# A change to a kernel

A Trainium2 kernel in raw Bass. Each change is traced through the code before it is run; then its result is given, and at the end why.

## The inputs

From the reference program:

~~~python
D_MODEL = 1024
BATCH = 1
SEQ = 512
DEPTH = 2
MIX_WIDTH = D_MODEL
ATTN_HEAD_DIM = 128
ATTN_HEADS = (MIX_WIDTH // 2) // ATTN_HEAD_DIM
ATTN_WIDTH = ATTN_HEADS * ATTN_HEAD_DIM
IDX_HEADS = 8
IDX_HEAD_DIM = 64
TOPK_MAX = 256
LRU_WIDTH = MIX_WIDTH - ATTN_WIDTH
LRU_BLOCKS = 8
LRU_BLOCK = LRU_WIDTH // LRU_BLOCKS
CONV_WIDTH = 4
LRU_C = 8.0
D_FF = 4 * D_MODEL
ROPE_THETA = 10000.0
Q_BLOCK = 128
LN_EPS = 1e-5
N_MOD = 6
SPLIT_SIZES = (ATTN_WIDTH, ATTN_WIDTH, ATTN_WIDTH,
               IDX_HEADS * IDX_HEAD_DIM, IDX_HEAD_DIM, IDX_HEADS,
               LRU_WIDTH, LRU_WIDTH)
IN_COLS = sum(SPLIT_SIZES)
kernel_name = "hymba_dsa_rglru_deepnorm_adaln"
~~~

The reference program's inputs, by name, type and shape:

~~~text
x: float32 [1, 512, 1024]
c: float32 [1, 1024]
positions: int32 [1, 512]
w_mod: float32 [2, 1024, 6144]
b_mod: float32 [2, 6144]
w_in: float32 [2, 1024, 3144]
conv_w: float32 [2, 4, 512]
conv_b: float32 [2, 512]
w_gate_a: float32 [2, 8, 64, 64]
b_gate_a: float32 [2, 512]
w_gate_x: float32 [2, 8, 64, 64]
b_gate_x: float32 [2, 512]
lru_lambda: float32 [2, 512]
g_attn_out: float32 [2, 512]
g_lru_out: float32 [2, 512]
w_out: float32 [2, 1024, 1024]
ln1_g: float32 [2, 1024]
ln1_b: float32 [2, 1024]
w_up: float32 [2, 1024, 4096]
w_down: float32 [2, 4096, 1024]
ln2_g: float32 [2, 1024]
ln2_b: float32 [2, 1024]
~~~

## The kernel

This version passes the check below. Parts that the changes do not touch are left out, as marked.

~~~python
import numpy as np
import concourse.bass as bass
from concourse import mybir
from contextlib import ExitStack
F32 = mybir.dt.float32
F32R = mybir.dt.float32r
I32 = mybir.dt.int32
ALU = mybir.AluOpType
ACT = mybir.ActivationFunctionType
AX_X = mybir.AxisListType.X
P = 128
DEPTH, D, T, DFF = 2, 1024, 512, 4096
DK = D // P
TT = T // P
HEADS, DH = 4, 128
IDX_HEADS, IDX_DH = 8, 64
TOPK = min(256, T // 4)
AW = HEADS * DH
LW = D - AW
LT = LW // P
CONV = 4
LRU_C = 8.0
LN_EPS = 1e-5
ALPHA = (2.0 * DEPTH) ** 0.25
# ... lines 25 to 30 left out
for _name, _n in (("q", AW), ("k", AW), ("v", AW), ("qi", IDX_HEADS * IDX_DH), ("kiwi", IDX_DH + IDX_HEADS),
                  ("xr", LW), ("yg", LW)):
    COL[_name] = _at
    _at += _n
KIWI = IDX_DH + IDX_HEADS
PRE = ["qi", "xr", "v", "k", "q", "yg", "out0", "out1"]
CHUNK = ["up0", "up1", "down0", "down1"]
NC = DFF // D
# ... lines 39 to 44 stand in the diff
_at = 0
for _name, _n in (("b_mod", 6 * DK), ("conv_w", CONV * LT), ("conv_b", LT), ("b_gate_a", LT), ("b_gate_x", LT),
                  ("lru_lambda", LT), ("g_attn_out", HEADS), ("g_lru_out", LT), ("ln1_g", DK), ("ln1_b", DK),
                  ("ln2_g", DK), ("ln2_b", DK)):
# ... lines 49 to 58 left out
UNITS = [(i, h) for i in range(TT) for h in range(HEADS)]
IDX = [(i, h) for i in range(1, TT) for h in range(IDX_HEADS)]
_pre = {b: [n + str(b) for n in PRE[:6]] for b in range(4)}
# ... lines 62 to 65 left out
for _b in range(4):
    _pre[_b] += [f"out0{_b}"]
_pre[4] = (["kiwi", "wi"] + [f"vt{m}" for m in range(HEADS)] + [f"gr{m}" for m in range(LT)] +
# ... lines 69 to 74 left out
for _b in range(4):
    _chunk[4 + _b] = [f"up1{_b}", f"down1{_b}"]
_post = {b: [] for b in range(8)}
_post[4], _post[5] = ["sums_b", "rb_b"], ["mb_b"]
def uses_before(b, name, l, c=None):
    per = len(_pre[b]) + NC * len(_chunk[b]) + len(_post[b])
    if c is not None:
        return l * per + c * len(_chunk[b]) + (len(_pre[b]) + _chunk[b].index(name) + 1)
# ... lines 83 to 88 stand in the diff
    return l * GROUPS + c * len(CHUNK) + (len(PRE) + CHUNK.index(name))
def bank_set(name):
    return 4 if name in ("out1", "up1", "down1") else 0
ACC_AT = {1: 0, 2: 2 * P, 3: 5 * P}
def trunk_kernel(nc, A, out):
    ctx = ExitStack()
    with ctx:
# ... lines 96 to 101 left out
        def sb(name, shape, dt=F32, at=None):
            n = 4 * int(np.prod(shape[1:]))
            return nc.alloc_sbuf_tensor_at(name, shape, dt, offset=place(n) if at is None else at)
        K2 = 4 * T
        x = sb("resid", [P, DK, T])
        a_at = place(16 * K2)
        a_hi = sb("a_hi", [P, DK, T], F32R, a_at)
        a_lo = sb("a_lo", [P, DK, T], F32R, a_at + 8 * K2)
        th = sb("lru_root", [P, LT, T], F32, a_at)
        gi = sb("lru_gate", [P, LT, T], F32, a_at + 4 * K2)
        lru_a = sb("lru_a", [P, LT, T], F32, a_at + 8 * K2)
        sq_l = sb("lru_sq", [P, LT, T], F32, a_at + 12 * K2)
        mod_rows = sb("mod_rows", [P, T], F32, a_at)
        ys = sb("y_out", [P, TT, D], F32, a_at)
        g_last = sb("g_last", [P, D], F32, a_at + 8 * K2)
        b_last = sb("b_last", [P, D], F32, a_at + 10 * K2)
        b_at = place(16 * K2)
        b_hi = sb("b_hi", [P, DK, T], F32R, b_at)
        b_lo = sb("b_lo", [P, DK, T], F32R, b_at + 8 * K2)
        qi = sb("qi_rot", [P, 4, T], F32, b_at)
        ao = sb("attn_out", [P, HEADS, T], F32, b_at)
        q = sb("q_rot", [P, HEADS, T], F32, b_at + 4 * K2)
        k = sb("k_rot", [P, HEADS, T], F32, b_at + 8 * K2)
        v = sb("v_tok", [P, TT, AW], F32, b_at + 12 * K2)
        xs = sb("x_in", [P, TT, D], F32, b_at)
        raw = sb("w_raw", [P, PAIRS, 2, T])
        w_hi = sb("w_hi", [P, PAIRS, 2, T], F32R)
        w_lo_at = place(8 * K2)
        w_lo = sb("w_lo", [P, PAIRS, 2, T], F32R, w_lo_at)
        kiwi_raw = sb("kiwi_raw", [P, DK, KIWI], F32, b_at + 12 * K2)
        kiwi_hi = sb("kiwi_hi", [P, DK, KIWI], F32R, b_at + 12 * K2 + 4 * DK * KIWI)
        kiwi_lo = sb("kiwi_lo", [P, DK, KIWI], F32R, b_at + 12 * K2 + 8 * DK * KIWI)
        mod_at = place(MR * 8 * DK * P)
        mod_raw = sb("mod_raw", [P, MR, DK, 2 * P], F32, mod_at)
        first_mod = [sb(f"first_mod{n}", [P, DK, 2 * P], F32, at) for n, at in enumerate(
            [mod_at, mod_at + 4 * K2, a_at, a_at + 4 * K2, a_at + 8 * K2, a_at + 12 * K2, w_lo_at, w_lo_at + 4 * K2])]
        ki_a = sb("ki_even", [P, T])
        ki_b = sb("ki_odd", [P, T])
        xr_at = place(4 * LT * (T + CONV - 1))
        xr = sb("xr", [P, LT, T + CONV - 1], F32, xr_at)
        probs = sb("probs", [P, 4, T], F32, xr_at)
        ln_sq = sb("ln_sq", [P, 2, T], F32, xr_at)
        xc_at = place(4 * K2)
        xc = sb("xc", [P, LT, T], F32, xc_at)
        yg_at = place(4 * K2)
        yg = sb("gelu_gate", [P, LT, T], F32, yg_at)
        ang = sb("angles", [P, 4, T], F32, yg_at)
        cos_m, sin_m, cos_i, sin_i = (sb(n, [P, T]) for n in ("cos_m", "sin_m", "cos_i", "sin_i"))
# ... lines 150 to 152 left out
        ln_q = sb("ln_q", [P, T], F32, acc_at + K2)
        causal = sb("causal", [P, TT * P])
        full_at = place(2 * K2)
        rel = sb("idx_rel", [P, 2, T], F32, full_at)
        probs_t = sb("probs_t", [P, 2, T], F32, full_at)
        full = sb("unsplit", [P, 2, T], F32, full_at)
        diag = sb("diag", [P, TT, P], F32, full_at)
# ... lines 160 to 167 stand in the diff
        pos = sb("positions_b", [P, T], I32, rope_at)
        turns_i = sb("turns_i", [P, T], I32, rope_at + K2)
        posf = sb("positions_f", [P, T], F32, rope_at + 2 * K2)
        stage = sb("vec_rows", [P, DEPTH, P], F32, full_at)
        blk = sb("gate_blocks", [P, 2, LT, P])
        vecs = sb("vecs", [P, DEPTH, P])
        vec = sb("vec", [P, NV])
        ident = sb("ident", [P, P])
# ... lines 176 to 185 left out
        wi = sb("wi", [P, TT, IDX_HEADS])
# ... lines 187 to 191 left out
        spt = sb("spt", [P, 4, DEPTH, LT])
        mx, negm, rsum, rinv = (small[:, n, :] for n in range(4))
        banks = [ctx.enter_context(nc.psum_tensor(f"bank{b}", [P, T], F32)) for b in range(8)]
        def sem(name):
            return ctx.enter_context(nc.semaphore(name))
        full_s = [sem(f"bank_full{b}") for b in range(8)]
        free_s = [sem(f"bank_free{b}") for b in range(8)]
        raw_in = [sem(f"raw_in{s}") for s in range(PAIRS)]
        kiwi_in, kiwi_hi_s, kiwi_lo_s = sem("kiwi_in"), sem("kiwi_hi_done"), sem("kiwi_lo_done")
        hi_split, lo_split = sem("hi_split"), sem("lo_split")
# ... lines 202 to 214 left out
        rope_done = sem("rope_done")
# ... lines 216 to 239 left out
            def settle(self):
                if self.n:
                    self.eng.wait_ge(self.s, self.n)
# ... lines 243 to 261 left out
        def pair_views(name, p):
# ... lines 263 to 265 left out
            for s in range(2):
                for head in range(2):
                    src = raw[:, p, s, :].rearrange("p (m head half d) -> p head m half d", m=4, head=2, half=2)[:, head]
                    hi, lo = (w[:, p, s, :].rearrange("p (m half head d) -> p head m half d", m=4, head=2, half=2)[:, head]
# ... lines 270 to 277 left out
        def _(sp):
# ... lines 279 to 285 left out
            def load_pair(src, l, name, p, c=None):
                g = group_at(name, l, c)
                sp.wait_ge(lo_split, g * PAIRS + (p + 1))
# ... lines 289 to 317 left out
            sp.wait_ge(full_s[7], uses_before(7, "up13", DEPTH - 1, NC - 1) + 1)
            for dst, name in ((g_last, "ln2_g"), (b_last, "ln2_b")):
                sp.dma_start(dst[:, :], A[name][DEPTH - 1:DEPTH, :].broadcast_to([P, D])).then_inc(gb_in, 16)
# ... lines 321 to 330 left out
        def _(pool):
            gp = nc.gpsimd
            gp.memset(ident[:, :], 0.0).then_inc(p_const, 1)
# ... lines 334 to 346 left out
            gp.memset(ki_a[:, :], 0.0).then_inc(p_const, 1)
            gp.memset(ki_b[:, :], 0.0).then_inc(p_const, 1)
# ... lines 349 to 388 left out
        def _(pe):
            mm = nc.tensor.matmul
            def turn(dst, src, idn):
                return nc.tensor.transpose(dst, src, idn)
# ... lines 393 to 410 left out
            def turn_x():
                pe.wait_ge(p_in_x, 16 * TT)
                for m in range(DK):
                    if m >= 4:
                        pe.wait_ge(p_act, m - 4 + 2)
                    for n in range(TT):
                        last = turn(banks[m % 4][:, n * P:(n + 1) * P], xs[:, n, m * P:(m + 1) * P], ident[:, :])
# ... lines 418 to 425 left out
            for count, n in enumerate(FIRST_SUMMED):
                summed_pair(2 * n, first_mod[n], count + 1)
            def late_mod(l, n):
                if n == 0:
                    pe.wait_ge(free_s[7], uses_before(7, "out13", l))
                    pe.wait_ge(mods_out, l * (NC + 1) + 1)
                pe.wait_ge(mod_in[n % MR], l * (16 * MOD_PAIRS // MR) + 16 * (n // MR + 1))
                row = n // 2
                for kk in range(DK):
                    at = kk % QUADS * QUAD
                    o = banks[7][at:at + MOD_ROWS, n % 2 * 2 * P:(n % 2 + 1) * 2 * P]
# ... lines 437 to 443 stand in the diff
                    parts = [(p, [(p, s, m) for s in range(2) for m in range(4)]) for p in range(PAIRS // 2)]
                    parts.append((PAIRS - 1, [(p, s, m) for m in range(4) for p in range(PAIRS // 2, PAIRS) for s in range(2)]))
# ... lines 446 to 456 stand in the diff
                        if p == 0 and s == 0:
                            pe.wait_ge(free_s[set_ + m], uses_before(set_ + m, f"{name}{m}", l, c))
                            if m == 3 and mods_before is not None:
                                pe.wait_ge(mods_out, mods_before)
                        wh, wl = (w[:, p, s, m * P:(m + 1) * P] for w in (w_hi, w_lo))
                        o = banks[set_ + m][:, :]
                        first, fin = p == 0 and s == 0, p == PAIRS - 1 and s == 1
                        mm(o, wh, hi[:, kk, :], start=first, stop=False)
                        mm(o, wh, lo[:, kk, :], start=False, stop=False)
                        last = mm(o, wl, hi[:, kk, :], start=False, stop=fin)
                        if fin:
                            last.then_inc(full_s[set_ + m], 1)
                        elif p < PAIRS - 1 and s == 1 and m == 3:
                            last.then_inc(pair_used, 1)
            def a_ready(base):
                def wait(kk, n):
                    pe.wait_ge(a_lo_s, base + (2 + kk + 1))
                return wait
            def nothing(kk, n):
# ... lines 476 to 480 left out
            def idx_scores(i, l, heads=range(IDX_HEADS)):
                for h in heads:
                    u = IDX.index((i, h))
                    b = 5 + u % 2
                    pe.wait_ge(rope_done, l * 13 + 5)
                    pe.wait_ge(free_s[b], uses_before(b, f"idx{u}", l))
                    mm(banks[b][:, 0:(i + 1) * P], qi[:, h // 2, i * P:(i + 1) * P],
                       (ki_b if h % 2 else ki_a)[:, 0:(i + 1) * P], start=True, stop=True).then_inc(full_s[b], 1)
# ... lines 489 to 496 left out
            def turn_left():
                for b in range(4):
                    pe.wait_ge(free_s[b], uses_before(b, f"down0{b}", DEPTH - 1, NC - 1) + 1)
                for n in range(TT):
                    turn_y(n, n, range(4)).then_inc(y_turned[n], 1)
            def last_norm(l, n):
# ... lines 503 to 512 left out
                for b in (5, 6):
                    pe.wait_ge(free_s[b], uses_before(b, f"down1{b - 4}", l, NC - 1) + 1)
# ... lines 515 to 549 left out
            def layer(l):
                def turn_mods():
                    pe.wait_ge(mod_rows_s, l + 1)
                    pe.sem_inc(turns_begun, 1)
                    for t in range(TT):
# ... lines 555 to 561 stand in the diff
                for kk in range(DK):
                    o = banks[4][0:KIWI, :]
                    mm(o, kiwi_hi[:, kk, :], a_hi[:, kk, :], start=(kk == 0), stop=False)
# ... lines 565 to 595 stand in the diff
                    pe.wait_ge(conv_done, l * LT + (m + 1))
                    for g, (b, name) in enumerate(((4, f"gr{m}"), (5, f"gi{m}"))):
                        pe.wait_ge(free_s[b], uses_before(b, name, l))
                        mm(banks[b][:, :], blk[:, g, m, :], xc[:, m, :], start=True, stop=True).then_inc(full_s[b], 1)
# ... lines 600 to 605 left out
                def turned(u):
# ... lines 607 to 610 left out
                    for j in range(i + 1):
                        last = turn(banks[b][:, j * P:(j + 1) * P], probs[:, u % 4, j * P:(j + 1) * P], ident[:, :])
                    last.then_inc(full_s[b], 1)
                def values(u):
# ... lines 615 to 622 left out
                    last.then_inc(full_s[b] if h == HEADS - 1 else pv_done, 1)
                late_mod(l, 12)
                pe.wait_ge(rope_done, l * 13 + 13)
                pe.wait_ge(free_s[4], uses_before(4, f"vt{HEADS - 1}", l) + 1)
                scores(0)
                scores(1)
                for u in range(len(UNITS)):
                    if u + 2 < len(UNITS):
                        scores(u + 2)
                    if u in (3, 6, 9):
                        late_mod(l, 12 + u // 3)
# ... lines 634 to 645 left out
                for i in range(TT):
                    pe.wait_ge(free_s[i % 2], uses_before(i % 2, f"o{i}", l) + 1)
                    for h in range(HEADS):
                        last = mm(banks[5][:, i:i + 1], sq_a[:, i, h * P:(h + 1) * P], ones_d[:, 0:1],
                                  start=(h == 0), stop=(h == HEADS - 1))
                last.then_inc(full_s[5], 1)
                for n, (b, name, src) in enumerate(((4, "lrb", diag_l), (5, "arb", diag_a))):
                    pe.wait_ge(diag_done, l * 4 + (n + 1))
                    spread(b, name, l, src)
                group("out0", l, b_hi, b_lo, b_ready(l * (5 * DK)), order=OUT_ORDER)
                turn_mods()
                group("out1", l, b_hi, b_lo, nothing, order=OUT_ORDER, mods_before=l * (NC + 1) + 2, spaced=True)
                layer_norm(l, "", l * 2 + 1)
                def chunk(l, c, last):
                    group("up0", l, a_hi, a_lo, a_ready(l * 2 * DK + DK), c)
                    group("up1", l, a_hi, a_lo, nothing, c)
                    group("down0", l, b_hi, b_lo, b_ready(l * (5 * DK) + DK + c * DK), c)
                    if l < DEPTH - 1:
                        pe.wait_ge(free_s[7], uses_before(7, "down13", l, c))
# ... lines 665 to 671 stand in the diff
                    layer_norm(l, "_b", l * 2 + 2)
                else:
                    last_norm(l, l * 2 + 2)
            layers(pe, layer)
        @block.scalar
        def _(act):
            af = nc.scalar.activation
# ... lines 679 to 689 left out
            for l in range(DEPTH):
                n = P if l == 0 else NV
                last = af(vecs[:, l, 0:n], banks[4][:, l * P:l * P + n], ACT.Copy)
            last.then_inc(p_act, 1)
            act.wait_ge(p_act, 1)
            af(csil[:, :], vecs[:, 0, NV:P], ACT.Sigmoid).then_inc(p_sin, 1)
            at, n = VEC["lru_lambda"]
            af(spt[:, 0, :, :], vecs[:, :, at:at + n], ACT.Abs).then_inc(p_sin, 1)
            act.wait_ge(p_sin, 2)
            af(spt[:, 0, :, :], spt[:, 0, :, :], ACT.Exp, scale=-1.0).then_inc(p_sin, 1)
            for m in range(DK):
                act.wait_ge(p_pe, m + 2)
                af(x[:, m, :], banks[m % 4][:, :], ACT.Copy).then_inc(p_act, 1)
            act.wait_ge(p_ang, 1)
            for dst, src in ((sin_m, 0), (sin_i, 1), (cos_m, 2), (cos_i, 3)):
                af(dst[:, :], ang[:, src, :], ACT.Sin).then_inc(p_sin, 1)
            def split_hi(name, l, p, c=None):
                g = group_at(name, l, c)
                act.wait_ge(raw_in[p], 16 * (g + 1))
                if p < PAIRS - 1:
                    act.wait_ge(pair_used, g * (PAIRS - 1) + (p + 1))
# ... lines 711 to 722 left out
            def a_tile(l, blk, kk):
# ... lines 724 to 727 left out
                if kk:
                    af(full[:, kk % 2, :], x[:, kk, :], ACT.Identity, bias=b, scale=g)
                af(a_hi[:, kk, :], x[:, kk, :], ACT.Identity, bias=b, scale=g).then_inc(a_hi_s, 1)
            def scale_residual(blk):
                for kk in range(DK):
                    af(x[:, kk, :], x[:, kk, :], ACT.Identity, bias=gains[:, 4 * blk + 3, kk:kk + 1],
                       scale=gains[:, 4 * blk + 2, kk:kk + 1]).then_inc(x_scaled, 1)
            def slot(l, nxt, takeout, c=None, nc_=None):
                for p in range(PAIRS - 1):
                    split_hi(nxt, l, p, c if nc_ is None else nc_)
                takeout()
                split_hi(nxt, l, PAIRS - 1, c if nc_ is None else nc_)
            def ln_squares(l, base, ms, name, c=None):
                for m in ms:
# ... lines 742 to 745 left out
                    af(ln_sq[:, m % 2, :] if m else ln_q[:, :], x[:, m, :], ACT.Square).then_inc(ln_sq_s, 1)
            def root(n):
                act.wait_ge(var_done, n)
                af(stat[:, 2, :], stat[:, 2, :], ACT.Sqrt).then_inc(root_done, 1)
            def layer(l):
                if l == 0:
                    split_hi("qi", l, 0)
                    split_hi("qi", l, 1)
                act.wait_ge(gains_ready, l * 2 + 1)
                for kk in range(DK):
                    a_tile(l, 0, kk)
                    if kk == 1:
                        split_hi("qi", l, 2)
                    if kk == 3:
                        split_hi("qi", l, 3)
# ... lines 761 to 789 stand in the diff
                        af(xr[:, m, CONV - 1:], banks[m][:, :], ACT.Copy).then_inc(free_s[m], 1)
                slot(l, "v", xr_out)
                act.wait_ge(full_s[4], uses_before(4, "wi", l) + 1)
                af(wi[:, :, :].rearrange("p t h -> p (t h)"), banks[4][:, 0:TT * IDX_HEADS], ACT.Copy,
                   scale=IDX_HEADS ** -0.5).then_inc(free_s[4], 1)
                def idx_relu(i, heads=range(IDX_HEADS)):
                    if i == 1:
                        act.wait_ge(a_lo_s, l * 2 * DK + (DK + 2))
                    for h in heads:
                        u = IDX.index((i, h))
# ... lines 800 to 802 left out
                        af(rel[:, u % 2, 0:(i + 1) * P], banks[b][:, 0:(i + 1) * P], ACT.Relu).then_inc(free_s[b], 1)
                idx_relu(1)
                def yg_out():
                    for m in range(LT):
# ... lines 807 to 823 stand in the diff
                    af(v[:, :, m * DH:(m + 1) * DH], banks[4][:, :].rearrange("p (t d) -> p t d", t=TT),
                       ACT.Copy).then_inc(free_s[4], 1)
                for p in range(PAIRS):
                    split_hi("k", l, p)
                    if p == PAIRS - 2:
                        v_out_first()
# ... lines 830 to 841 stand in the diff
                    for b, name, dst, bias in ((4, "gr", th, "b_gate_a"), (5, "gi", gi, "b_gate_x")):
                        act.wait_ge(full_s[b], uses_before(b, f"{name}{m}", l) + 1)
                        af(dst[:, m, :], banks[b][:, :], ACT.Sigmoid, bias=vcol(bias, m)).then_inc(free_s[b], 1)
                def decays():
                    for m in range(LT):
                        act.wait_ge(free_s[4], uses_before(4, f"gr{m}", l) + 1)
                        af(lru_a[:, m, :], th[:, m, :], ACT.Exp, scale=neg_sp[:, m:m + 1]).then_inc(decay_done, 1)
                    for m in range(LT):
                        act.wait_ge(decay_done, l * LT + (m + 1))
                        af(th[:, m, :], th[:, m, :], ACT.Tanh, scale=vcol("lru_lambda", m)).then_inc(lru_exp, 1)
                def expo(u):
# ... lines 853 to 855 left out
                    af(pr, pr, ACT.Exp, bias=negm[:, u:u + 1], scale=SCALE, accum_out=rsum[:, u:u + 1]).then_inc(attn_exp, 1)
                def probs_turned(u):
# ... lines 858 to 860 left out
                    if u >= 2:
                        i2, h2 = UNITS[u - 2]
                        if h2 == HEADS - 1:
# ... lines 864 to 867 left out
                    af(probs_t[:, u % 2, 0:n], banks[b][:, 0:n], ACT.Copy).then_inc(free_s[b], 1)
                def attn_tile_out(i):
                    b = i % 2
                    act.wait_ge(full_s[b], uses_before(b, f"o{i}", l) + 1)
                    af(ao[:, :, i * P:(i + 1) * P], banks[b][:, :].rearrange("p (h q) -> p h q", h=HEADS), ACT.Copy)
                    af(sq_a[:, i, :], banks[b][:, :], ACT.Square).then_inc(free_s[b], 1)
                for u in range(len(UNITS)):
# ... lines 875 to 877 left out
                    if u >= 6 and (u - 2) % HEADS == 0:
                        attn_tile_out((u - 2) // HEADS - 1)
                    if u == 1:
                        decays()
                    if u == 7:
                        for m in range(LT):
                            act.wait_ge(lru_m, l * LT + (m + 1))
                            af(th[:, m, :], th[:, m, :], ACT.Sqrt).then_inc(lru_sqrt, 1)
                    if u >= 12:
                        m = u - 12
                        act.wait_ge(lru_out, l * LT + (m + 1))
                        af(sq_l[:, m, :], xc[:, m, :], ACT.Square).then_inc(sq_ready, 1)
# ... lines 890 to 894 left out
                af(mod_rows[:, :], banks[7][:, :], ACT.Copy).then_inc(mod_rows_s, 1)
                for n, kk in enumerate(OUT_ORDER):
                    act.wait_ge(m_full, l * DK + (n + 2))
                    af(b_hi[:, kk, :], full[:, n % 2, :], ACT.Copy).then_inc(b_hi_s, 1)
                def out_out(j):
                    def run():
                        ln_squares(l, l * 2, range(4 * j, 4 * j + 4), f"out{j}")
# ... lines 902 to 915 left out
                def chunk(l, c, last):
                    def hidden(j):
                        def hi(t):
# ... lines 919 to 921 left out
                            af(b_hi[:, t, :], ffsq[:, t % 2, :], ACT.Copy).then_inc(b_hi_s, 1)
                        def run():
                            for m in range(4):
                                t = 4 * j + m
                                b = bank_set(f"up{j}") + m
                                act.wait_ge(full_s[b], uses_before(b, f"up{j}{m}", l, c) + 1)
                                act.wait_ge(ff_sq, l * (NC * DK) + c * DK + (t + 1))
                                af(relu[:, t % 2, :], banks[b][:, :], ACT.Relu).then_inc(free_s[b], 1)
                                if m:
                                    hi(t - 1)
                            hi(4 * j + 3)
# ... lines 933 to 955 left out
        def _(ve):
            v_ = nc.vector
            step = Chain(ve, dve_step)
            tt, ts, stt = v_.tensor_tensor, v_.tensor_scalar, v_.scalar_tensor_tensor
# ... lines 960 to 962 left out
            ve.sem_inc(lo_split, PAIRS)
            ve.sem_inc(pair_used, PAIRS - 1)
# ... lines 965 to 973 left out
            tt(csil[:, :], csil[:, :], vecs[:, 0, NV:P], ALU.mult).then_inc(p_dve, 1)
# ... lines 975 to 1031 left out
            def fold_gains(blk, shift, scale, g, b):
# ... lines 1033 to 1038 left out
                tt(B, B, shift, ALU.add).then_inc(gains_ready, 1)
# ... lines 1040 to 1066 left out
            def split_lo(name, l, p, c=None):
                g = group_at(name, l, c)
                ve.wait_ge(hi_split, g * PAIRS + (p + 1))
                for src, hi, lo in pair_views(name, p):
                    last = tt(lo, src, hi.bitcast(F32), ALU.subtract)
                last.then_inc(lo_split, 1)
            def center(kk):
                step(tt(x[:, kk, :], x[:, kk, :], banks[5][:, :], ALU.subtract))
            def norm_tile(kk):
                step.settle()
                tt(x[:, kk, :], x[:, kk, :], banks[4][:, :], ALU.mult).then_inc(xn_ready, 1)
# ... lines 1078 to 1100 left out
            def a_lo_tile(l, blk, kk):
                ve.wait_ge(a_hi_s, l * 2 * DK + (blk * DK + kk + 1))
                tt(a_lo[:, kk, :], full[:, kk % 2, :], a_hi[:, kk, :].bitcast(F32), ALU.subtract).then_inc(a_lo_s, 1)
# ... lines 1104 to 1139 left out
            def ln_sum(l, name, m, c=None):
# ... lines 1141 to 1144 left out
                else:
                    step.settle()
                    ins = tt(ln_s[:, :], ln_s[:, :], x[:, m, :], ALU.add)
# ... lines 1148 to 1151 left out
            def slot(l, nxt, work, c=None, nc_=None):
                cn = c if nc_ is None else nc_
                for p in range(PAIRS - 1):
                    split_lo(nxt, l, p, cn)
                    work[p]()
                split_lo(nxt, l, PAIRS - 1, cn)
            def none():
                pass
            def layer(l):
                if l == 0:
                    split_lo("qi", l, 0)
                    center(0)
                    center(1)
                    norms(l, 0, lambda n: split_lo("qi", l, n + 1), (2, 3, 5))
                else:
                    norms(l, 0, lambda n: split_lo("qi", l, n + 2), (3, 5))
                step(v_.memset(xr[:, :, 0:CONV - 1], 0.0))
                step(v_.tensor_copy(vec[:, :], vecs[:, l, 0:NV]))
                ve.wait_ge(kiwi_hi_s, l + 1)
                tt(kiwi_lo[:, :, :], kiwi_raw[:, :, :], kiwi_hi[:, :, :].bitcast(F32), ALU.subtract).then_inc(kiwi_lo_s, 1)
                step.settle()
# ... lines 1173 to 1197 stand in the diff
                    for h in range(IDX_HEADS):
                        u = IDX.index((i, h))
                        b = 5 + u % 2
                        n = (i + 1) * P
# ... lines 1202 to 1204 left out
                        stt(acc_of(i), rel[:, u % 2, 0:n], wi[:, i, h:h + 1],
# ... lines 1206 to 1208 left out
                def topk(upto):
                    for r in range(rounds[0], upto):
                        i = 1 + r // per
                        if r % per == 0:
                            ve.wait_ge(idx_acc, l * len(IDX) + (2 + i * IDX_HEADS))
                            ve.sem_inc(dve_step, 1)
                            step.n += 1
                        step.settle()
                        step(v_.max(best[:, :], acc_of(i)))
                        step.settle()
                        step(v_.match_replace(acc_of(i), best[:, :], acc_of(i), TAKEN))
                        if r % per == per - 1:
                            step.settle()
                            step(ts(acc_of(i), acc_of(i), TAKEN, -BIG, ALU.not_equal, ALU.mult))
                    rounds[0] = max(rounds[0], upto)
                def conv(m):
                    if m == 0:
                        step.settle()
                    ve.wait_ge(free_s[m], uses_before(m, f"xr{m}", l) + 1)
                    for j in range(CONV):
                        w = vcol("conv_w", j * LT + m)
                        src = xr[:, m, j:j + T]
                        if j == 0:
                            step(ts(xc[:, m, :], src, w, vcol("conv_b", m), ALU.mult, ALU.add))
                        else:
                            step.settle()
                            ins = stt(xc[:, m, :], src, w, xc[:, m, :], ALU.mult, ALU.add)
                            if j == CONV - 1:
                                ins.then_inc(conv_done, 1)
                            else:
# ... lines 1239 to 1245 stand in the diff
                    ve.wait_ge(conv_done, l * LT + (m + 1))
                    step(tt(xc[:, m, :], xc[:, m, :], gi[:, m, :], ALU.mult))
                    ve.wait_ge(lru_exp, l * LT + (m + 1))
                    step.settle()
                    step(tt(gi[:, m, :], lru_a[:, m, :], lru_a[:, m, :], ALU.mult))
                    step.settle()
                    stt(th[:, m, :], gi[:, m, :], 1.0, th[:, m, :], ALU.add, ALU.mult).then_inc(lru_m, 1)
                def lru_scan(m):
                    ve.wait_ge(lru_sqrt, l * LT + (m + 1))
                    step(tt(th[:, m, :], th[:, m, :], xc[:, m, :], ALU.mult))
                    step.settle()
                    step(v_.tensor_tensor_scan(gi[:, m, :], lru_a[:, m, :], th[:, m, :], 0.0, ALU.mult, ALU.add))
                    step.settle()
# ... lines 1259 to 1272 stand in the diff
                    n = (i + 1) * P
                    ve.wait_ge(full_s[b], uses_before(b, f"s{u}", l) + 1)
                    if u >= 4:
                        ve.wait_ge(full_s[2 + u % 2], uses_before(2 + u % 2, f"pt{u - 4}", l) + 1)
                    pr = probs[:, u % 4, 0:n]
                    tt(pr, banks[b][:, 0:n], bias_of(i), ALU.add).then_inc(free_s[b], 1)
# ... lines 1279 to 1289 left out
                for u in range(len(UNITS)):
                    i, h = UNITS[u]
                    if i:
                        topk(i * per)
                        step.settle()
                    mask_scores(u)
                    topk(min(39 + u + 1, 3 * per))
                    if 3 <= u < 3 + LT:
                        lru_input(u - 3)
                    elif 8 <= u < 8 + LT:
# ... lines 1300 to 1307 left out
                def merged_lo(n):
                    kk = OUT_ORDER[n]
                    ve.wait_ge(b_hi_s, l * (5 * DK) + (n + 1))
                    tt(b_lo[:, kk, :], full[:, n % 2, :], b_hi[:, kk, :].bitcast(F32), ALU.subtract).then_inc(b_lo_s, 1)
# ... lines 1312 to 1337 left out
                def out_out(j):
                    def run():
                        for m in range(4 * j, 4 * j + 4):
                            residual(l, f"out{j}", m, 2)
                            if m < DK - 1:
                                ln_sum(l, f"out{j}", m)
# ... lines 1344 to 1351 left out
                def chunk(l, c, last):
                    def hidden(j):
                        b0 = l * (5 * DK) + c * DK + DK
                        def lo(t):
                            ve.wait_ge(b_hi_s, b0 + (t + 1))
                            tt(b_lo[:, t, :], ffsq[:, t % 2, :], b_hi[:, t, :].bitcast(F32), ALU.subtract).then_inc(b_lo_s, 1)
                        def run():
                            for m in range(4):
                                t = 4 * j + m
                                b = bank_set(f"up{j}") + m
                                ve.wait_ge(free_s[b], uses_before(b, f"up{j}{m}", l, c) + 1)
                                ve.wait_ge(b_hi_s, b0 + t - 1)
                                ve.wait_ge(b_lo_s, b0 + t - 1)
                                tt(ffsq[:, t % 2, :], relu[:, t % 2, :], relu[:, t % 2, :], ALU.mult).then_inc(ff_sq, 1)
                                if m:
                                    lo(t - 1)
                            lo(4 * j + 3)
                        return run
                    def down_out(j):
                        def run():
                            for m in range(4 * j, 4 * j + 4):
                                residual(l, f"down{j}", m, 5, c)
                                if last and m < DK - 1:
                                    ln_sum(l, f"down{j}", m, c)
                        return run
                    def weigh_next(n):
                        def run():
                            ve.wait_ge(mod_in[n], l * (16 * MOD_PAIRS // MR) + c * 16 + (16 * LATE_PAIRS // MR + 16))
                            weigh(mod_raw[:, n, :, :])
# ... lines 1381 to 1427 left out
            def right_scale(k):
                n = RIGHT_ORDER[k]
                ve.wait_ge(y_centred, k + 1)
                tt(ys[:, n, T:2 * T], banks[4 + n][:, :], g_last[:, T:2 * T], ALU.mult).then_inc(y_scaled, 1)
# ... lines 1432 to 1467 left out
~~~

## The check

Each version is built for the chip and then run in the instruction-level simulator with its race detector on. The run must end, and the outputs must be finite and agree with the reference within bounds. A version can fail by a data race, a semaphore race, a deadlock, NaN or inf, wrong values, a read of memory that it has not written, or a refusal by the build. The simulator fills memory that was never written with NaN and refuses most reads of bytes that still belong to an earlier tile.

## Change 1, to the kernel above

~~~diff
--- before.py
+++ after.py
@@ -39,6 +39,7 @@
 PAIRS = 4
 GROUPS = len(PRE) + NC * len(CHUNK)
 OUT_ORDER = [4, 5, 6, 7, 0, 1, 2, 3]
+HALF = DK * 4 // 2
 RIGHT_ORDER = [1, 2, 3, 0]
 MR = 2
 VEC = {}
@@ -83,6 +84,10 @@
     if name in _post[b]:
         return l * per + (len(_pre[b]) + NC * len(_chunk[b]) + _post[b].index(name) + 1)
     return l * per + (_pre[b].index(name) + 1)
+RING = 4
+RING_TILES = [f"qi{m}" for m in range(4)] + ["kiwi", "kiwi_swapped"] + [n + str(m) for n in "vkq" for m in range(HEADS)]
+def ring_of(name, m=""):
+    return RING_TILES.index(f"{name}{m}") % RING
 def group_at(name, l, c=None):
     if c is None:
         return l * GROUPS + PRE.index(name)
@@ -160,8 +165,7 @@
         diag_l = sb("diag_lru", [P, TT, P], F32, acc_at)
         diag_a = sb("diag_attn", [P, TT, P], F32, acc_at + K2)
         rope_at = place(4 * K2)
-        rraw = sb("rope_raw", [P, 2, T], F32, rope_at)
-        rrot = sb("rope_swapped", [P, 2, T], F32, rope_at + 2 * K2)
+        ring = sb("turned_ring", [P, RING, T], F32, rope_at)
         relu = sb("ff_relu", [P, 2, T], F32, rope_at)
         ffsq = sb("ff_square", [P, 2, T], F32, rope_at + 2 * K2)
         sq_a = sb("attn_sq", [P, TT, T], F32, rope_at)
@@ -437,7 +441,7 @@
                     last = mm(o, csil_w[:, kk, MOD_ROWS - 1 - row:2 * MOD_ROWS - 1 - row], mod_raw[:, n % MR, kk, :],
                               start=(n == 0 and kk < QUADS), stop=(n == LATE_PAIRS - 1 and kk >= DK - QUADS))
                 last.then_inc(mod_used, 1)
-            def group(name, l, hi, lo, ready, c=None, order=range(DK), mods_before=None, spaced=False, half_way=None):
+            def group(name, l, hi, lo, ready, c=None, order=range(DK), mods_before=None, spaced=False, between=None):
                 set_ = bank_set(name)
                 g = group_at(name, l, c)
                 if spaced:
@@ -446,11 +450,15 @@
                 else:
                     parts = [(p, [(p, s, m) for s in range(2) for m in range(4)]) for p in range(PAIRS - 1)]
                     parts.append((PAIRS - 1, [(PAIRS - 1, s, m) for m in range(4) for s in range(2)]))
-                for n, (upto, steps) in enumerate(parts):
-                    if n == PAIRS // 2 and half_way is not None:
-                        half_way()
-                    pe.wait_ge(lo_split, g * PAIRS + (PAIRS + upto + 1))
-                    for p, s, m in steps:
+                between = between or {}
+                done = 0
+                for upto, steps in parts:
+                    for n, (p, s, m) in enumerate(steps):
+                        if done in between:
+                            between[done]()
+                        done += 1
+                        if n == 0:
+                            pe.wait_ge(lo_split, g * PAIRS + (PAIRS + upto + 1))
                         kk = order[2 * p + s]
                         if m == 0:
                             ready(kk, 2 * p + s)
@@ -555,7 +563,7 @@
                         last = mm(banks[7][:, t * MOD_ROWS:(t + 1) * MOD_ROWS], mod_rows[:, t * P:(t + 1) * P],
                                   quad_rows[:, :], start=True, stop=True)
                     last.then_inc(mods_turned, 1)
-                group("qi", l, a_hi, a_lo, a_ready(l * 2 * DK), half_way=lambda: late_mod(l, 0))
+                group("qi", l, a_hi, a_lo, a_ready(l * 2 * DK), between={HALF: lambda: late_mod(l, 0)})
                 late_mod(l, 1)
                 pe.wait_ge(kiwi_lo_s, l + 1)
                 pe.wait_ge(free_s[4], uses_before(4, "kiwi", l))
@@ -565,31 +573,36 @@
                     mm(o, kiwi_hi[:, kk, :], a_lo[:, kk, :], start=False, stop=False)
                     last = mm(o, kiwi_lo[:, kk, :], a_hi[:, kk, :], start=False, stop=(kk == DK - 1))
                 last.then_inc(full_s[4], 1)
-                group("xr", l, a_hi, a_lo, nothing, half_way=lambda: late_mod(l, 2))
+                group("xr", l, a_hi, a_lo, nothing, between={HALF: lambda: late_mod(l, 2)})
                 late_mod(l, 3)
                 pe.wait_ge(free_s[4], uses_before(4, "kiwi", l) + 1)
                 pe.wait_ge(free_s[4], uses_before(4, "wi", l))
                 pe.sem_inc(turns_begun, 1)
                 for n in range(TT):
-                    last = turn(banks[4][:, n * IDX_HEADS:(n + 1) * IDX_HEADS], rraw[64:64 + IDX_HEADS, 0, n * P:(n + 1) * P],
+                    last = turn(banks[4][:, n * IDX_HEADS:(n + 1) * IDX_HEADS], ring[64:64 + IDX_HEADS, ring_of("kiwi"), n * P:(n + 1) * P],
                                 ident[64:64 + IDX_HEADS, 64:64 + IDX_HEADS])
                 last.then_inc(full_s[4], 1)
-                idx_scores(1, l)
-                group("v", l, a_hi, a_lo, nothing, half_way=lambda: late_mod(l, 4))
+                def idx_head(i, h):
+                    return lambda: idx_scores(i, l, (h,))
+                def turn_v(m):
+                    def run():
+                        pe.wait_ge(free_s[m], uses_before(m, f"v{m}", l) + 1)
+                        pe.wait_ge(free_s[4], uses_before(4, f"vt{m}", l))
+                        for n in range(TT):
+                            last = turn(banks[4][:, n * P:(n + 1) * P], ring[:, ring_of("v", m), n * P:(n + 1) * P], ident[:, :])
+                        last.then_inc(full_s[4], 1)
+                    return run
+                group("v", l, a_hi, a_lo, nothing, between={
+                    **{2 * h + 1: idx_head(1, h) for h in range(IDX_HEADS)}, HALF: lambda: late_mod(l, 4)})
                 late_mod(l, 5)
-                for m in range(HEADS):
-                    pe.wait_ge(free_s[m], uses_before(m, f"v{m}", l) + 1)
-                    pe.wait_ge(free_s[4], uses_before(4, f"vt{m}", l))
-                    for n in range(TT):
-                        last = turn(banks[4][:, n * P:(n + 1) * P], rraw[:, (5 + m) % 2, n * P:(n + 1) * P], ident[:, :])
-                    last.then_inc(full_s[4], 1)
-                    idx_scores(2, l, (2 * m, 2 * m + 1))
-                group("k", l, a_hi, a_lo, nothing, half_way=lambda: late_mod(l, 6))
+                group("k", l, a_hi, a_lo, nothing, between={
+                    **{4 * m + 2: turn_v(m) for m in range(HEADS)},
+                    **{4 + 3 * h: idx_head(2, h) for h in range(IDX_HEADS)}, HALF + 1: lambda: late_mod(l, 6)})
                 late_mod(l, 7)
-                idx_scores(3, l)
-                group("q", l, a_hi, a_lo, nothing, half_way=lambda: late_mod(l, 8))
+                group("q", l, a_hi, a_lo, nothing, between={
+                    **{2 * h + 1: idx_head(3, h) for h in range(IDX_HEADS)}, HALF: lambda: late_mod(l, 8)})
                 late_mod(l, 9)
-                group("yg", l, a_hi, a_lo, nothing, half_way=lambda: late_mod(l, 10))
+                group("yg", l, a_hi, a_lo, nothing, between={HALF: lambda: late_mod(l, 10)})
                 late_mod(l, 11)
                 pe.wait_ge(gate_in, l * 64 + 64)
                 for m in range(LT):
@@ -665,7 +678,7 @@
                         for n in range(2):
                             summed_pair(2 * n, mod_raw[:, n, :, :],
                                         l * NEXT_PAIRS + c * 2 + (len(FIRST_SUMMED) + n + 1))
-                    group("down1", l, b_hi, b_lo, nothing, c, spaced=last, half_way=turn_left if last and l == DEPTH - 1 else None,
+                    group("down1", l, b_hi, b_lo, nothing, c, spaced=last, between={HALF: turn_left} if last and l == DEPTH - 1 else None,
                           mods_before=l * (NC + 1) + c + 3 if l < DEPTH - 1 else None)
                 chunks(pe, l, chunk)
                 if l < DEPTH - 1:
@@ -761,29 +774,37 @@
                 act.wait_ge(kiwi_in, 16 * (l + 1))
                 af(kiwi_hi[:, :, :], kiwi_raw[:, :, :], ACT.Copy).then_inc(kiwi_hi_s, 1)
                 scale_residual(0)
-                def ring_free(t):
-                    t -= 2
-                    if 5 <= t < 9:
-                        act.wait_ge(full_s[4], uses_before(4, f"vt{t - 5}", l) + 1)
-                    elif t >= 0:
-                        act.wait_ge(rope_done, l * 13 + (t + 1 if t < 5 else t - 3))
-                def rope_tile(name, t, m):
-                    b = m
-                    ring_free(t)
-                    act.wait_ge(full_s[b], uses_before(b, f"{name}{m}", l) + 1)
-                    af(rraw[:, t % 2, :], banks[b][:, :], ACT.Copy)
-                    af(rrot[0:64, t % 2, :], banks[b][64:P, :], ACT.Copy)
-                    af(rrot[64:P, t % 2, :], banks[b][0:64, :], ACT.Copy).then_inc(free_s[b], 1)
+                def ring_free(name, m=""):
+                    t = RING_TILES.index(f"{name}{m}") - RING
+                    if t < 0:
+                        return
+                    if t < 4:
+                        act.wait_ge(rope_done, l * 13 + (t + 1))
+                    elif t < 6:
+                        act.wait_ge(rope_done, l * 13 + 5)
+                        act.wait_ge(full_s[4], uses_before(4, "wi", l) + 1)
+                    elif t < 6 + HEADS:
+                        act.wait_ge(full_s[4], uses_before(4, f"vt{t - 6}", l) + 1)
+                    else:
+                        act.wait_ge(rope_done, l * 13 + (t - 4))
+                def rope_tile(name, dst, m):
+                    r = ring_of(name, m)
+                    act.wait_ge(full_s[m], uses_before(m, f"{name}{m}", l) + 1)
+                    af(dst, banks[m][:, :], ACT.Copy)
+                    ring_free(name, m)
+                    af(ring[0:64, r, :], banks[m][64:P, :], ACT.Copy)
+                    af(ring[64:P, r, :], banks[m][0:64, :], ACT.Copy).then_inc(free_s[m], 1)
                 def qi_out():
                     for m in range(4):
-                        rope_tile("qi", m, m)
+                        rope_tile("qi", qi[:, m, :], m)
                 act.wait_ge(vec_ready, l + 1)
                 slot(l, "xr", qi_out)
-                ring_free(4)
+                ring_free("kiwi")
+                ring_free("kiwi_swapped")
                 act.wait_ge(full_s[4], uses_before(4, "kiwi", l) + 1)
-                af(rraw[0:KIWI, 0, :], banks[4][0:KIWI, :], ACT.Copy)
-                af(rrot[0:32, 0, :], banks[4][32:64, :], ACT.Copy)
-                af(rrot[32:64, 0, :], banks[4][0:32, :], ACT.Copy).then_inc(free_s[4], 1)
+                af(ring[0:KIWI, ring_of("kiwi"), :], banks[4][0:KIWI, :], ACT.Copy)
+                af(ring[0:32, ring_of("kiwi_swapped"), :], banks[4][32:64, :], ACT.Copy)
+                af(ring[32:64, ring_of("kiwi_swapped"), :], banks[4][0:32, :], ACT.Copy).then_inc(free_s[4], 1)
                 def xr_out():
                     for m in range(LT):
                         act.wait_ge(full_s[m], uses_before(m, f"xr{m}", l) + 1)
@@ -807,17 +828,13 @@
                         act.wait_ge(full_s[m], uses_before(m, f"yg{m}", l) + 1)
                         af(yg[:, m, :], banks[m][:, :], ACT.Gelu_apprx_tanh).then_inc(free_s[m], 1)
                 def v_out_first():
-                    for m in range(2):
-                        v_copy(m)
-                def v_copy(m):
-                    ring_free(5 + m)
-                    act.wait_ge(full_s[m], uses_before(m, f"v{m}", l) + 1)
-                    af(rraw[:, (5 + m) % 2, :], banks[m][:, :], ACT.Copy).then_inc(free_s[m], 1)
+                    for m in range(HEADS):
+                        ring_free("v", m)
+                        act.wait_ge(full_s[m], uses_before(m, f"v{m}", l) + 1)
+                        af(ring[:, ring_of("v", m), :], banks[m][:, :], ACT.Copy).then_inc(free_s[m], 1)
                 def v_out():
                     for m in range(HEADS):
                         vt_out(m)
-                        if m + 2 < HEADS:
-                            v_copy(m + 2)
                         idx_relu(2, (2 * m, 2 * m + 1))
                 def vt_out(m):
                     act.wait_ge(full_s[4], uses_before(4, f"vt{m}", l) + 1)
@@ -830,12 +847,12 @@
                 v_out()
                 def k_out():
                     for m in range(HEADS):
-                        rope_tile("k", 9 + m, m)
+                        rope_tile("k", k[:, m, :], m)
                 slot(l, "q", k_out)
                 idx_relu(3)
                 def q_out():
                     for m in range(HEADS):
-                        rope_tile("q", 13 + m, m)
+                        rope_tile("q", q[:, m, :], m)
                 slot(l, "yg", q_out)
                 slot(l, "out0", yg_out)
                 for m in range(LT):
@@ -1173,25 +1190,26 @@
                 step(ts(neg_sp[:, :], vcol("lru_lambda", 0, LT), -1.0, None, ALU.mult))
                 step.settle()
                 ve.sem_inc(vec_ready, 1)
-                def rope(name, t, m, dst, cos, sin):
-                    s = t % 2
+                def rope(name, m, dst, cos, sin):
+                    swapped = ring[:, ring_of(name, m), :]
                     ve.wait_ge(free_s[m], uses_before(m, f"{name}{m}", l) + 1)
-                    step(tt(rraw[:, s, :], rraw[:, s, :], cos[:, :], ALU.mult))
-                    step(tt(rrot[:, s, :], rrot[:, s, :], sin[:, :], ALU.mult))
+                    step(tt(swapped, swapped, sin[:, :], ALU.mult))
+                    step(tt(dst, dst, cos[:, :], ALU.mult))
                     step.settle()
-                    tt(dst, rraw[:, s, :], rrot[:, s, :], ALU.add).then_inc(rope_done, 1)
+                    tt(dst, dst, swapped, ALU.add).then_inc(rope_done, 1)
                 def qi_out():
                     for m in range(4):
-                        rope("qi", m, m, qi[:, m, :], cos_i, sin_i)
+                        rope("qi", m, qi[:, m, :], cos_i, sin_i)
                 slot(l, "xr", (none, none, qi_out))
                 ve.wait_ge(free_s[4], uses_before(4, "kiwi", l) + 1)
-                step(tt(rraw[0:64, 0, :], rraw[0:64, 0, :], cos_i[0:64, :], ALU.mult))
-                step(tt(rrot[0:64, 0, :], rrot[0:64, 0, :], sin_i[0:64, :], ALU.mult))
-                step.settle()
-                tt(ki_a[0:32, :], rraw[0:32, 0, :], rrot[0:32, 0, :], ALU.add)
-                tt(ki_b[32:64, :], rraw[0:32, 0, :], rrot[0:32, 0, :], ALU.add)
-                tt(ki_a[64:96, :], rraw[32:64, 0, :], rrot[32:64, 0, :], ALU.subtract)
-                tt(ki_b[96:P, :], rraw[32:64, 0, :], rrot[32:64, 0, :], ALU.subtract).then_inc(rope_done, 1)
+                straight, swapped = ring[:, ring_of("kiwi"), :], ring[:, ring_of("kiwi_swapped"), :]
+                step(tt(straight[0:64], straight[0:64], cos_i[0:64, :], ALU.mult))
+                step(tt(swapped[0:64], swapped[0:64], sin_i[0:64, :], ALU.mult))
+                step.settle()
+                tt(ki_a[0:32, :], straight[0:32], swapped[0:32], ALU.add)
+                tt(ki_b[32:64, :], straight[0:32], swapped[0:32], ALU.add)
+                tt(ki_a[64:96, :], straight[32:64], swapped[32:64], ALU.subtract)
+                tt(ki_b[96:P, :], straight[32:64], swapped[32:64], ALU.subtract).then_inc(rope_done, 1)
                 def idx_add(i):
                     if i == 1:
                         ve.wait_ge(free_s[4], uses_before(4, "wi", l) + 1)
@@ -1239,7 +1257,7 @@
                                 step(ins)
                 slot(l, "v", (none, none, none))
                 idx_add(1)
-                slot(l, "k", (lambda: conv(0), lambda: (conv(1), conv(2)), lambda: conv(3)))
+                slot(l, "k", (lambda: (conv(0), conv(1)), lambda: (conv(2), conv(3)), lambda: topk(4)))
                 idx_add(2)
                 def lru_input(m):
                     ve.wait_ge(free_s[5], uses_before(5, f"gi{m}", l) + 1)
@@ -1259,14 +1277,14 @@
                     tt(xc[:, m, :], gi[:, m, :], yg[:, m, :], ALU.mult).then_inc(lru_out, 1)
                 def k_out():
                     for m in range(HEADS):
-                        rope("k", 9 + m, m, k[:, m, :], cos_m, sin_m)
-                slot(l, "q", (lambda: topk(5), lambda: topk(9), lambda: (topk(12), k_out())))
+                        rope("k", m, k[:, m, :], cos_m, sin_m)
+                slot(l, "q", (lambda: topk(8), lambda: topk(12), lambda: (topk(15), k_out())))
                 idx_add(3)
                 def q_out():
                     for m in range(HEADS):
-                        rope("q", 13 + m, m, q[:, m, :], cos_m, sin_m)
-                slot(l, "yg", (lambda: topk(17), lambda: topk(22), lambda: (topk(26), q_out())))
-                slot(l, "out0", (lambda: topk(31), lambda: topk(35), lambda: topk(39)))
+                        rope("q", m, q[:, m, :], cos_m, sin_m)
+                slot(l, "yg", (lambda: topk(19), lambda: topk(23), lambda: (topk(26), q_out())))
+                slot(l, "out0", (lambda: topk(30), lambda: topk(34), lambda: topk(39)))
                 def mask_scores(u):
                     i, h = UNITS[u]
                     b = 5 + u % 2
~~~

### Trace

1. The diff in order, without judgement.
 - `HALF = DK * 4 // 2` = 16.
 - `RING = 4`, an 18-entry `RING_TILES`, and `ring_of`.
 - `rraw`/`rrot` become `ring` [P, 4, T] at `rope_at`.
 - `group` takes a dict `between`, keyed by steps done, in place of `half_way`.
 - PE: `qi` and `xr` use key HALF. `wi` turns read `ring`. The `v`, `k` and `q` groups carry index heads, `k` also the `v` turns (banks 4, 5, 6; `full_s`, `free_s`). `yg` and `down1` use HALF.
 - ACT: new `ring_free`; `rope_tile` writes `qi`, `k`, `q` directly and the swapped half to `ring`; kiwi goes to two ring slots; all four `v` copies move ahead of `v_out`.
 - DVE: `rope` works in `dst` in place; kiwi reads ring slots; conv and `topk` calls are redistributed.

2. Is the new ring the same size and fully written? `rraw` and `rrot` took 2*K2 each. `[P, 4, T]` fp32 takes 4*K2 with K2 = 2048 bytes, so there is no growth. `rope_tile` writes partitions 0:64 and 64:P of its slot before DVE reads all 128. Kiwi writes 0:72 of slot 0 and 0:64 of slot 1. DVE reads 0:64 of both, and the `wi` turns read 64:72 of slot 0. Closed.

3. Are the slots reused safely? The indices are qi 0–3, kiwi 4, swapped 5, v 6–9, k 10–13, q 14–17. The slots are qi 0..3, kiwi 0, swapped 1, then for each of v, k, q 2, 3, 0, 1.
 - Kiwi waits `rope_done` 1 and swapped waits 2.
 - v0 and v1 wait 3 and 4, after qi2 and qi3.
 - v2 and v3 wait 5 and the `wi` full count, covering both readers of slot 0.
 - k0..k3 wait vt0..vt3.
 - q0..q3 have t = 10..13 and wait 6..9, which are k0..k3 after four qi and one kiwi.
 The total per layer is 13, as the constant says. Closed by the branches of `ring_free`.

4. May ACT write `qi`, `k`, `q` directly while `b_hi`/`b_lo` of the earlier layer are read there? `act.wait_ge(full_s[m], ...)` precedes `af(dst, ...)`. That increment is on a matmul of the current group, after the old `down1` matmuls. The Trainium skill's TensorE page states that MATMULs start and complete in program order, so those reads have ended. In layer 0 the same wait follows `turn_x`, which reads `xs`. DVE's reads of `b_hi` end before the `b_lo` counts that PE awaited. Closed.

5. Is DVE's in-place rope ordered? It waits `free_s`, whose increment is on the third ACT copy, behind the `dst` copy; the PSUM page calls the ScalarE queue strict FIFO. Two products go through `step`, then `step.settle()`, then the sum increments `rope_done`. PE reads `qi` and `ki` only after `rope_done, l * 13 + 5`, and `k` and `q` after 13. Both inputs start at the same partition in each kiwi instruction. `straight[0:64]` slices the leading dimension of an access pattern, as `[:, head]` elsewhere indexes one partly. Closed.

6. Does HALF keep the old place? A normal group has parts of 8, 8, 8, 8 steps. The spaced one has 8, 8, 16. The old `n == 2` is step 16 in both, ahead of the `lo_split` wait, and the new test also precedes that wait. Closed.

7. Do the dict keys stay distinct? In `v` and `q` the heads take `2 * h + 1` = 1, 3, ..., 15, and HALF is 16; all distinct. In `k`:
 - `**{4 * m + 2: turn_v(m) ...}` gives 2, 6, 10, 14.
 - `**{4 + 3 * h: idx_head(2, h) ...}` gives 4, 7, 10, 13, 16, 19, 22, 25.
 - `HALF + 1` is 17.
 Key 10 occurs twice: m = 2 and h = 2. A later entry of a dict display replaces an earlier one, so `between[10]` is `idx_head(2, 2)`. `turn_v(2)` is never called.

8. What does the missing call cost? Bank 4's list starts `["kiwi", "wi"] + vt0..vt3`. With `uses_before` returning index + 1 in layer 0, the free thresholds are kiwi 1, wi 2, vt0 3, vt1 4, vt2 5, vt3 6. The full thresholds are one higher: 2, 3, 4, 5, 6, 7. After vt1 has been turned and copied out, `full_s[4]` = 5 and `free_s[4]` = 5.

9. Does PE reach that state? During `v`, `idx_head(1, h)` from h = 2 on needs ACT's `idx_relu(1)`, which follows `split_hi` of all `v` pairs and the `wi` copy. DVE reaches `idx_add(1)` after `split_lo` of `v`. No printed wait there looks back at PE's later steps. In `k`, step 2 runs `turn_v(0)` after ACT's `v_out_first`, which sits after `split_hi("k", l, 2)`. Steps 4, 6 and 7 run head 0, `turn_v(1)` and head 1. At 10 head 2 needs head 0's bank, freed by `idx_relu(2, (0, 1))` after `vt_out(0)`. At 13 head 3 needs head 1's, from the same call. Some lines of `split_hi` and DVE's indexing are left out; nothing printed stops PE before step 14.

10. At step 14 PE runs `turn_v(3)`: `pe.wait_ge(free_s[4], uses_before(4, f"vt{m}", l))` needs 6. The sixth free comes from ACT's `vt_out(2)`, after `act.wait_ge(full_s[4], uses_before(4, f"vt{m}", l) + 1)`, which needs 6. `full_s[4]` is 5, and its next increment is on the turn inside `turn_v(3)` itself. PE waits for ACT and ACT waits for PE. Could another increment supply it? The next bank-4 user in PE order is `gr0`, after all of `k`, `q` and `yg`, behind the blocked wait. No.

11. Remaining places, briefly. DVE's `topk(4)` needs only tile 1's index sums, and `topk(15)` enters tile 2 after `idx_add(2)`. Both conv pairs wait for `free_s` of `xr`. No fault appears in these.

12. Weighing: the ring, the direct writes and the HALF conversion hold. The repeated key 10 drops one of the four `v` turns on every schedule, in layer 0. It leaves no early wrong value, since ACT waits before it would copy v2 and the next turn waits for that copy. The forecast is a hang, with PE at `free_s[4]` and ACT at `full_s[4]`, before any output is written.

Verdict before the run: it deadlocks (chance of passing: 2 in 100).

### Result

The version deadlocked.

~~~text
DeadlockException: Deadlock detected!
simulate(): machine quiescent with 26 timeline(s) still parked — deadlock:
  core 0 I-1648: parked on SemWait { wait: SyncWait { sync_type: semaphore, id: 112, ant_name: Some("bank_free4"), wait_mode: sem_ge_imm, wait_value: Some(6), wait_reg: None }, receive_overhead_ns: 29 }
  core 0 I-211: parked on SemWait { wait: SyncWait { sync_type: semaphore, id: 124, ant_name: Some("lo_split"), wait_mode: sem_ge_imm, wait_value: Some(21), wait_reg: None }, receive_overhead_ns: 0 }
  core 0 I-6175: parked on SemWait { wait: SyncWait { sync_type: semaphore, id: 104, ant_name: Some("bank_full4"), wait_mode: sem_ge_imm, wait_value: Some(6), wait_reg: None }, receive_overhead_ns: 8 }
[cut]
~~~

## Trying a fix

Steps 7 to 10 found this: key 10 loses turn_v(2). I-1648's bank_free4 at 6 is PE's wait in turn_v(3); I-6175's bank_full4 at 6 is ACT's in vt_out(2). I-211's lo_split 21 belongs to neither. The repair must separate the keys yet keep turn_v(3) behind head 3.

~~~diff
--- before.py
+++ after.py
@@ -597,5 +597,5 @@
                 late_mod(l, 5)
                 group("k", l, a_hi, a_lo, nothing, between={
-                    **{4 * m + 2: turn_v(m) for m in range(HEADS)},
+                    **{3 * m + 5: turn_v(m) for m in range(HEADS)},
                     **{4 + 3 * h: idx_head(2, h) for h in range(IDX_HEADS)}, HALF + 1: lambda: late_mod(l, 6)})
                 late_mod(l, 7)
~~~

Turns now take keys 5, 8, 11, 14; heads keep 4, 7, ..., 25 and the late pair 17, all distinct. Before each turn m above 0, heads up to 2m - 1 have been issued, so ACT can reach vt_out(m - 1). Head 2 at 10 follows turn 0. Counts and space stay. The risk is a race or wait later in the changed ring or top-k schedule that the hang hid; the traced waits make a pass likely. Chance of passing: 85 in 100.

The patched version passed the check.

The run confirms that four separate turn keys end the hang; the patched version was not run on a chip. The patch cures the fault: `turn_v(2)` is issued, and no overlap or part of the change is given up. One claim of the forecast is false: "heads up to 2m - 1 have been issued". Before turn m, heads 0 to m have been; `vt_out(m - 1)` needs only those up to 2m - 3.

## Why change 1 failed

The deciding rule comes from the code's language: a dict display that repeats a key keeps the last value, without an error. In the kernel before the change, a plain `for m in range(HEADS)` loop issued every turn, so no other call could displace a turn.

A chip would hang too (not run): the debugging page of the Trainium skill lists unsatisfiable semaphore waits as a cause of hangs.

The trace in hindsight. The trace's forecast of a hang was right. Step 7 decided it by listing the keys, and steps 8 and 10 gave both parked values. One detail of step 11 is false: `TOPK` is 128, which at eight values for each `v_.max` makes `per` 16 (its line is left out), so `topk(15)` stays in tile 1 and `topk(19)` is the first call to enter tile 2. It is harmless, since `idx_add(2)` precedes both calls. Step 9 said that `split_hi` and DVE's indexing are partly left out; the message settles that PE and ACT did get as far as those two waits. The ring reuse of step 3, the direct writes of step 4 and the in-place rope of step 5 also stand in the patched version, so its pass supports them in the simulator.

To carry over. When straight-line calls become a dict keyed by step number and merged from several progressions, list all the keys and check that none repeats. A dropped call that carried a semaphore increment can leave a counted wait after it unmet.
